# A change to a kernel

A Trainium2 kernel in raw Bass for eight cores. Each change is traced through the code before it is run; then its result is given, and at the end why.

## The reference

~~~python
import jax, jax.numpy as jnp
from jax import lax
import numpy as np
D_MODEL = 2048
BATCH = 1
SEQ = 16384
DEPTH = 1
MIX_WIDTH = D_MODEL
CONV_WIDTH = D_MODEL // 2
ATTN_WIDTH = MIX_WIDTH - CONV_WIDTH
HEAD_DIM = 64
N_HEADS = ATTN_WIDTH // HEAD_DIM
N_KV_HEADS = 2
GQA_GROUP = N_HEADS // N_KV_HEADS
KV_WIDTH = N_KV_HEADS * HEAD_DIM
CONV_KERNEL = 31
WINDOW = 128
BLOCK = 128
ROPE_THETA = 500000.0
ROTARY_DIM = HEAD_DIM // 4
RMS_EPS = 1e-6
LN_EPS = 1e-5
NEG_INF = -1e30
SPLIT_SIZES = (ATTN_WIDTH, KV_WIDTH, KV_WIDTH, ATTN_WIDTH,
               CONV_WIDTH, CONV_WIDTH, CONV_WIDTH)
IN_COLS = sum(SPLIT_SIZES)
SPLIT_POINTS = tuple(int(v) for v in np.cumsum(SPLIT_SIZES)[:-1])
kernel_name = "hymba_conformer_swa_sink_hybrid"
def rms_norm(x, g):
    xf = x.astype(jnp.float32)
    y = xf * lax.rsqrt(jnp.mean(xf * xf, axis=-1, keepdims=True) + RMS_EPS)
    return (y * g.astype(jnp.float32)).astype(x.dtype)
def layer_norm(x, g, b):
    xf = x.astype(jnp.float32)
    mu = jnp.mean(xf, axis=-1, keepdims=True)
    var = jnp.mean(jnp.square(xf - mu), axis=-1, keepdims=True)
    y = (xf - mu) * lax.rsqrt(var + LN_EPS)
    return (y * g.astype(jnp.float32) + b.astype(jnp.float32)).astype(x.dtype)
def rope_cos_sin(positions):
    inv_freq = ROPE_THETA ** (-jnp.arange(0, ROTARY_DIM, 2, dtype=jnp.float32) / ROTARY_DIM)
    ang = positions.astype(jnp.float32)[..., None] * inv_freq
    return jnp.cos(ang)[:, :, None, :], jnp.sin(ang)[:, :, None, :]
def partial_rope(x, cos, sin):
    half = ROTARY_DIM // 2
    cos = cos.astype(x.dtype)
    sin = sin.astype(x.dtype)
    x1 = x[..., :half]
    x2 = x[..., half:ROTARY_DIM]
    return jnp.concatenate([x1 * cos - x2 * sin, x2 * cos + x1 * sin, x[..., ROTARY_DIM:]], axis=-1)
def sliding_window_attention(q, k, v, sinks):
    B, S = q.shape[0], q.shape[1]
    nb = S // BLOCK
    qb = q.reshape(B, nb, BLOCK, N_KV_HEADS, GQA_GROUP, HEAD_DIM)
    kb = k.reshape(B, nb, BLOCK, N_KV_HEADS, HEAD_DIM)
    vb = v.reshape(B, nb, BLOCK, N_KV_HEADS, HEAD_DIM)
    pad = ((0, 0), (1, 0), (0, 0), (0, 0), (0, 0))
    kw = jnp.concatenate([jnp.pad(kb, pad)[:, :-1], kb], axis=2)
    vw = jnp.concatenate([jnp.pad(vb, pad)[:, :-1], vb], axis=2)
    scale = HEAD_DIM ** -0.5
    scores = jnp.einsum('bnqkgd,bnskd->bnkgqs', qb, kw).astype(jnp.float32) * scale
    q_pos = jnp.arange(BLOCK)[:, None] + BLOCK
    k_pos = jnp.arange(2 * BLOCK)[None, :]
    rel = q_pos - k_pos
    band = (rel >= 0) & (rel < WINDOW)
    has_prev = (jnp.arange(nb)[:, None, None] > 0) | (k_pos[None] >= BLOCK)
    mask = band[None] & has_prev
    scores = jnp.where(mask[None, :, None, None], scores, NEG_INF)
    sink = sinks.astype(jnp.float32).reshape(1, 1, N_KV_HEADS, GQA_GROUP, 1, 1)
    m = jnp.maximum(jnp.max(scores, axis=-1, keepdims=True), sink)
    e = jnp.exp(scores - m)
    denom = jnp.sum(e, axis=-1, keepdims=True) + jnp.exp(sink - m)
    probs = (e / denom).astype(v.dtype)
    out = jnp.einsum('bnkgqs,bnskd->bnqkgd', probs, vw)
    return out.reshape(B, S, N_HEADS * HEAD_DIM)
def conformer_conv(val, gate, w_dw, b_dw, ln_g, ln_b, w_pw, b_pw):
    h = val * jax.nn.sigmoid(gate)
    h = lax.conv_general_dilated(
        h, w_dw[:, None, :].astype(h.dtype), window_strides=(1,),
        padding=[(CONV_KERNEL - 1, 0)], dimension_numbers=('NWC', 'WIO', 'NWC'),
        feature_group_count=CONV_WIDTH) + b_dw
    h = jax.nn.silu(layer_norm(h, ln_g, ln_b))
    return h @ w_pw + b_pw
def setup_inputs(seed: int = 0) -> dict:
    key = jax.random.key(seed)
    ks = jax.random.split(key, 16)
    f32 = jnp.float32
    x = jax.random.normal(ks[0], (BATCH, SEQ, D_MODEL), f32)
    positions = jnp.broadcast_to(jnp.arange(SEQ, dtype=jnp.int32), (BATCH, SEQ))
    pre_norm_g = 1.0 + 0.05 * jax.random.normal(ks[1], (DEPTH, D_MODEL), f32)
    w_in = jax.random.normal(ks[2], (DEPTH, D_MODEL, IN_COLS), f32) * D_MODEL ** -0.5
    b_in = 0.02 * jax.random.normal(ks[3], (DEPTH, IN_COLS), f32)
    sinks = jax.random.normal(ks[4], (DEPTH, N_HEADS), f32)
    w_dw = jax.random.normal(ks[5], (DEPTH, CONV_KERNEL, CONV_WIDTH), f32) * CONV_KERNEL ** -0.5
    b_dw = 0.02 * jax.random.normal(ks[6], (DEPTH, CONV_WIDTH), f32)
    conv_ln_g = 1.0 + 0.05 * jax.random.normal(ks[7], (DEPTH, CONV_WIDTH), f32)
    conv_ln_b = 0.02 * jax.random.normal(ks[8], (DEPTH, CONV_WIDTH), f32)
    w_pw = jax.random.normal(ks[9], (DEPTH, CONV_WIDTH, CONV_WIDTH), f32) * CONV_WIDTH ** -0.5
    b_pw = 0.02 * jax.random.normal(ks[10], (DEPTH, CONV_WIDTH), f32)
    w_out = jax.random.normal(ks[11], (DEPTH, MIX_WIDTH, D_MODEL), f32) * MIX_WIDTH ** -0.5
    b_out = 0.02 * jax.random.normal(ks[12], (DEPTH, D_MODEL), f32)
    post_norm_g = 1.0 + 0.05 * jax.random.normal(ks[13], (DEPTH, D_MODEL), f32)
    return {"x": x, "positions": positions, "pre_norm_g": pre_norm_g, "w_in": w_in, "b_in": b_in,
            "sinks": sinks, "w_dw": w_dw, "b_dw": b_dw, "conv_ln_g": conv_ln_g, "conv_ln_b": conv_ln_b,
            "w_pw": w_pw, "b_pw": b_pw, "w_out": w_out, "b_out": b_out, "post_norm_g": post_norm_g}
def reference(x, positions, pre_norm_g, w_in, b_in, sinks, w_dw, b_dw, conv_ln_g, conv_ln_b,
              w_pw, b_pw, w_out, b_out, post_norm_g):
    B, S = x.shape[0], x.shape[1]
    cos, sin = rope_cos_sin(positions)
    for l in range(DEPTH):
        h = rms_norm(x, pre_norm_g[l])
        p = h @ w_in[l] + b_in[l]
        q, k, v, g_attn, glu_val, glu_gate, g_conv = jnp.split(p, SPLIT_POINTS, axis=-1)
        q = partial_rope(q.reshape(B, S, N_HEADS, HEAD_DIM), cos, sin)
        k = partial_rope(k.reshape(B, S, N_KV_HEADS, HEAD_DIM), cos, sin)
        v = v.reshape(B, S, N_KV_HEADS, HEAD_DIM)
        attn = sliding_window_attention(q, k, v, sinks[l]) * jax.nn.silu(g_attn)
        conv = conformer_conv(glu_val, glu_gate, w_dw[l], b_dw[l], conv_ln_g[l], conv_ln_b[l],
                              w_pw[l], b_pw[l]) * jax.nn.silu(g_conv)
        y = jnp.concatenate([attn, conv], axis=-1) @ w_out[l] + b_out[l]
        x = x + rms_norm(y, post_norm_g[l])
    return x
~~~

## The kernel

This version passes the check below. Parts that the changes do not touch are left out, as marked.

~~~python
import contextlib
import numpy as np
import concourse.bass as bass
import concourse.mybir as mybir
from concourse.bass_utils import run_bass_kernel_spmd
F32 = mybir.dt.float32
BF16 = mybir.dt.bfloat16
I32 = mybir.dt.int32
U8 = mybir.dt.uint8
U16 = mybir.dt.uint16
ALU = mybir.AluOpType
AF = mybir.ActivationFunctionType
SELF_SYNC = {'pe': False, 'act': True, 'dve': True, 'pool': True, 'sp': False}
class T:
    __slots__ = ("name", "w", "r")
    def __init__(self, name):
        self.name = name
        self.w = None
        self.r = {}
class _DSem:
    def __init__(self, sem, name):
        self.sem = sem
        self.count = 0
        self.name = name
class _Op:
    __slots__ = ("eng", "fn", "seq", "waits", "marked", "dma", "rank", "kn", "gseq")
    def __init__(self, eng, fn, seq):
        self.eng = eng
        self.fn = fn
        self.seq = seq
        self.waits = []
        self.marked = False
        self.dma = None
        self.rank = 0
        self.kn = None
class Ctx:
    ENGS = ('pe', 'act', 'dve', 'pool', 'sp')
    def __init__(self, nc):
        self.nc = nc
        self.ops = {e: [] for e in self.ENGS}
        self.known = {e: {} for e in self.ENGS}
        self.stack = contextlib.ExitStack()
        self.esem = {}
        self.dsems = []
# ... lines 45 to 57 left out
    def dsem(self, name):
        s = self.stack.enter_context(self.nc.semaphore("ds_" + name))
        d = _DSem(s, name)
        self.dsems.append(d)
        return d
# ... lines 63 to 73 left out
    def _emit(self, E, fn, R, W, dma=None, nowait=False, group=False):
        R = self._flat(R)
        W = self._flat(W)
        deps = []
        if not nowait:
# ... lines 79 to 88 left out
        for d in deps:
            if d[0] == 'eng':
                _, Fe, seq = d
# ... lines 92 to 102 left out
            else:
                _, ds, val = d
# ... lines 105 to 129 left out
    def op(self, E, fn, R=(), W=()):
        return self._emit(E, fn, R, W)
    def dma(self, E, out, in_, ds, R=(), W=(), nowait=False, group=False, **kw):
        return self._emit(E, lambda e: e.dma_start(out=out, in_=in_, **kw), R, W, dma=ds, nowait=nowait, group=group)
    def finish(self, out_sems):
        nc = self.nc
        op = _Op('sp', None, len(self.ops['sp']))
        for ds in out_sems:
            op.waits.append(('dma', ds, ds.count))
# ... lines 139 to 147 left out
        def replay(eng_name):
            def run(e):
                for o in ops[eng_name]:
                    waits = o.waits
                    attach = None
                    if eng_name in ('dve', 'pool') and o.fn is not None and o.dma is None and waits:
# ... lines 154 to 168 left out
                    if o.dma is not None:
                        ins.then_inc(o.dma.sem, 16)
# ... lines 171 to 179 left out
D = 2048
SEQ = 16384
NCORES = 8
TPC = SEQ // NCORES
HALO = 128
SUP = 1024
NSUP = TPC // SUP
NJ = SUP // 128
NTIL = TPC // 128 + 1
INC = 5376
# ... lines 190 to 214 left out
class Buf:
    __slots__ = ("ap", "ts", "off", "nbytes")
    def __init__(self, ap, ts, off, nbytes):
        self.ap = ap
        self.ts = ts
        self.off = off
        self.nbytes = nbytes
def _esz(dt):
    return 2 if dt in (BF16, U16) else (1 if dt == U8 else 4)
def build_program():
    nc = bass.Bass("TRN2", target_bir_lowering=False)
    x_ext = nc.dram_tensor("x_ext", [TPC + HALO, D], F32, kind="ExternalInput").ap()
    pos_t = nc.dram_tensor("pos_t", [128, NTIL], I32, kind="ExternalInput").ap()
    w_in = nc.dram_tensor("w_in", [128, 16 * INC], F32, kind="ExternalInput").ap()
# ... lines 229 to 234 left out
    bqkv_d = nc.dram_tensor("bqkv_bc", [128, 1280], F32, kind="ExternalInput").ap()
    out_d = nc.dram_tensor("out", [TPC, D], F32, kind="ExternalOutput").ap()
    def wv(src, col0, ncols, k0=0, nk=16, kt=16):
        return src[:, col0 * kt + k0 * ncols:col0 * kt + (k0 + nk) * ncols].rearrange("p (k n) -> p k n", n=ncols)
    cx = Ctx(nc)
    with cx:
        O_XT = 9216
        O_MIX = O_XT + 36864
        O_WB = O_MIX + 32768
        O_Y = O_WB + 32768
        O_Z = O_Y + 32768
        O_KV = O_Z + 16384
        O_CV = O_KV + 7168
        O_AT = O_CV + 17920
# ... lines 249 to 251 left out
        def mk(off, shape, dt):
            n = int(np.prod(shape))
            nb = n * _esz(dt)
            assert off % 4 == 0 and off + nb <= ARENA, (off, nb)
            ap = arena[:, off:off + nb].bitcast(dt)
            if len(shape) == 2:
                ap = ap.rearrange("p (a b) -> p a b", b=shape[1])
            elif len(shape) == 3:
                ap = ap.rearrange("p (a b c) -> p a b c", b=shape[1], c=shape[2])
            elif len(shape) == 4:
                ap = ap.rearrange("p (a b c d) -> p a b c d", b=shape[1], c=shape[2], d=shape[3])
            return Buf(ap, BT[off // BLK:(off + nb - 1) // BLK + 1], off, nb)
        class Bump:
            def __init__(self, start, end):
                self.p = start
                self.end = end
# ... lines 268 to 274 left out
        def own(shape, dt, name):
            b_ = bp(shape, dt, align=32)
# ... lines 277 to 289 left out
        kvt = own([3, 128], BF16, "kvt")
# ... lines 291 to 298 left out
        cp = _CP()
# ... lines 300 to 304 left out
        bank = [psum[:, i * 512:(i + 1) * 512] for i in range(8)]
        bank_bf = [b.bitcast(BF16) for b in bank]
        BK = [T(f"bk{i}") for i in range(8)]
        rot = {"list": list(range(8)), "i": 0}
        def nbank():
            L = rot["list"]
            b = L[rot["i"] % len(L)]
            rot["i"] += 1
            return b
        s_c = cx.dsem("const")
        s_c2 = cx.dsem("const2")
        s_c3 = cx.dsem("const3")
        s_wq = [cx.dsem("wq%d" % i) for i in range(4)]
        s_gpre = cx.dsem("gpre")
        s_bqkv = cx.dsem("bqkv")
        s_bkv = cx.dsem("bkv")
        s_gpost = cx.dsem("gpost")
        s_bout = cx.dsem("bout")
        s_x = [cx.dsem("x%d" % i) for i in range(5)]
        s_wb = [cx.dsem("wb0"), cx.dsem("wb1")]
# ... lines 325 to 343 stand in the diff
        kT_t = [T(f"kt{j}") for j in range(9)]
        V = mk(O_KV + 4608, [9, 2, 64], BF16)
        V_t = [T(f"v{j}") for j in range(9)]
        yT = [[mk(O_Y + c * 4096 + h * 2048, [512], F32) for h in range(2)] for c in range(8)]
# ... lines 348 to 352 left out
        pos_i = mk(O_CV, [NTIL], I32)
# ... lines 354 to 360 left out
        def rope_tables():
# ... lines 362 to 386 left out
        def late_consts():
            cx.op('dve', lambda e: e.tensor_copy(out=cst_bf.ap, in_=cp[:, C_MCUR:C_MCUR + 384].rearrange("p (a b) -> p a b", b=128)),
                  R=[cpb_], W=[cst_bf])
            cx.op('dve', lambda e: e.memset(ones_f.ap, 1.0 / 1024), W=[ones_f])
            cx.op('dve', lambda e: e.tensor_scalar(out=bgh.ap, in0=cp[:, C_BGLUG:C_BGLUG + 8], scalar1=0.5, scalar2=None,
                                                   op0=ALU.mult), R=[cpa], W=[bgh])
# ... lines 393 to 403 stand in the diff
            cx.dma('pool', wh.ap, wv(src, col0, 512, 0 if kt == 8 else 8 * h, 8, kt), sems[h], W=[wh])
            return wh
        def p1_bufs(s):
            if s == 0:
# ... lines 408 to 414 stand in the diff
            i = n % len(bufs[0])
            xb = bufs[0][i]
            row = s * SUP + j * 128
            extra = kT_t + V_t if s == 1 and i == 1 else []
            cx.dma('sp', xb.ap, x_ext[row:row + 128, :], s_x[i], R=R, W=[xb] + extra)
        def p1_sq(s, j, n, bufs, junk=None):
            xs, xns, gp = bufs
            xb = xs[n % len(xs)]
            out = junk or xns[n % len(xns)]
            sm = smp[n % 4]
            extra = xt_t[0] if s == 1 and j == 1 else []
            cx.op('act', lambda e: e.activation(out=out.ap, in_=xb.ap, func=AF.Square, accum_out=sm.ap[:, 0:1]),
                  R=[xb], W=[out, sm] + extra)
            cx.op('act', lambda e: e.activation(out=sm.ap[:, 1:2], in_=sm.ap[:, 0:1], func=AF.Sqrt, scale=1.0 / D,
                                                bias=RMS_EPS), R=[sm], W=[sm])
        def p1_n(s, j, n, bufs):
            xs, xns, gp = bufs
            xb = xs[n % len(xs)]
            xn = xns[n % len(xns)]
            sm = smp[n % 4]
            rsb = sm.ap[:, 1:2]
            cx.op('dve', lambda e: e.reciprocal(out=rsb, in_=rsb), R=[sm], W=[sm])
            cx.op('dve', lambda e: e.scalar_tensor_tensor(
                out=xn.ap, in0=xb.ap, scalar=rsb, in1=gp.ap, op0=ALU.mult, op1=ALU.mult),
                R=[xb, sm, gp], W=[xn])
            return xn
# ... lines 441 to 443 left out
        def p1_b(s, j, xn):
            bA, bB = nbank(), nbank()
            for k in range(16):
                bb = bA if k < 8 else bB
                cx.op('pe', lambda e, k=k, bb=bb: e.transpose(
                    out=bank_bf[bb][:, (k % 8) * 128:(k % 8 + 1) * 128],
                    in_=xn.ap[:, k * 128:(k + 1) * 128], identity=ident_bf),
                    R=[xn, cst_bf], W=[BK[bb]])
            xv = (XT0 if s == 0 else XT1).ap
            c0 = xcol(s, j)
# ... lines 454 to 463 stand in the diff
            xv = (XT0 if s == 0 else XT1).ap
            xts = xt_t[s]
            at = Bump(O_CV, O_AT)
            qf = [at([512], F32) for _ in range(2)]
            kvf = [at([256], F32) for _ in range(3)]
            kb2 = [at([2, 2, 64], BF16) for _ in range(3)]
            qb = [at([512], BF16) for _ in range(2)]
            rt1 = [at([8, 2, 8], F32) for _ in range(2)]
            rt2 = [at([8, 2, 8], F32) for _ in range(2)]
            if s == 0:
                KVW = mk(O_Z, [16, 256], BF16)
                bq = mk(O_Z + 8192, [1024], F32)
                bkv = mk(O_Z + 12288, [256], F32)
            else:
                KVW = mk(O_Z, [16, 256], BF16)
                bq = mk(O_XT + 32768, [1024], F32)
# ... lines 480 to 497 left out
            def kv_a(j):
                n = cnt["kv"]
                cnt["kv"] += 1
                kf, kb, r1, r2 = kvf[n % 3], kb2[n % 3], rt1[n % 2], rt2[n % 2]
                c0 = xcol(s, j)
# ... lines 503 to 511 left out
                cx.op('dve', lambda e: e.tensor_copy(
                    out=V.ap[:, j, :, :], in_=kf.ap[:, 128:256].rearrange("p (h d) -> p h d", d=64)),
                    R=[kf], W=[V_t[j]])
                return kb
            def kv_b(j, kb):
                bt = nbank()
                for g in range(2):
                    cx.op('pe', lambda e, g=g: e.transpose(
                        out=bank_bf[bt][:, g * 128:(g + 1) * 128], in_=kb.ap[:, g, :, :].rearrange("p a d -> p (a d)"),
                        identity=ident_bf), R=[kb, cst_bf], W=[BK[bt]])
# ... lines 522 to 543 stand in the diff
                for t in range(4):
                    cx.op('pe', lambda e, t=t: e.transpose(
                        out=bank_bf[bt][:, t * 128:(t + 1) * 128], in_=b_.ap[:, t * 128:(t + 1) * 128],
                        identity=ident_bf), R=[b_, cst_bf], W=[BK[bt]])
                cx.op('act', lambda e: e.copy(
                    out=MIX.ap[:, 4 * g:4 * g + 4, (j - 1) * 128:j * 128],
                    in_=bank_bf[bt][:, 0:512].rearrange("p (t n) -> p t n", n=128)),
                    R=[BK[bt]], W=[mix_t[4 * g + t][j - 1] for t in range(4)])
            lag = []
            def later(f, depth=2):
                lag.append(f)
                while len(lag) > depth - 1:
                    lag.pop(0)()
            def drain():
                while lag:
                    lag.pop(0)()
            rot["list"] = list(range(8))
            if s == 0:
                bufs = p1_bufs(0)
# ... lines 563 to 582 stand in the diff
                cx.op('dve', lambda e: e.memset(onesr.ap, 1.0), W=[onesr])
                cx.op('dve', lambda e: e.tensor_copy(out=idn.ap, in_=cp[:, C_ID:C_ID + 128]), R=[cpa], W=[idn])
                gpq = [mk(gp.off + n * 2048, [512], F32) for n in range(4)]
                for n in range(4):
                    cx.op('pe', lambda e, n=n: e.matmul(
                        out=bank[n], lhsT=onesr.ap[0:1, :], rhs=grow.ap[0:1, n * 512:(n + 1) * 512],
                        start=True, stop=True), R=[onesr, grow], W=[BK[n]])
                    cx.op('dve', lambda e, n=n: e.tensor_copy(
                        out=gpq[n].ap, in_=bank[n]), R=[BK[n]], W=[gpq[n]])
# ... lines 592 to 619 stand in the diff
                late_consts()
                for jj in order:
                    kb = kv_a(jj)
# ... lines 623 to 635 stand in the diff
            wga = [wload(w_in, 1280), None]
            for j in range(1, 9):
                b_ = q_a(1, j, wq1)
# ... lines 639 to 644 stand in the diff
                    c0 = xcol(s, 1) + t2 * 512
                    for k in range(16):
                        cx.op('pe', lambda e, k=k, b=b, c0=c0, c=c: e.matmul(
                            out=bank[b], lhsT=wga[c // 4].ap[:, k, (c % 4) * 128:(c % 4 + 1) * 128],
                            rhs=xv[:, k, c0:c0 + 512], start=(k == 0), stop=(k == 15)),
                            R=[wga[c // 4]] + xts[1 + 4 * t2:5 + 4 * t2], W=[BK[b]])
                    cx.op('act', lambda e, b=b, t2=t2, c=c: e.activation(
                        out=gateA[c].ap[:, t2 * 512:(t2 + 1) * 512], in_=bank[b], func=AF.Silu,
                        bias=cp[:, C_BGA + c:C_BGA + c + 1]), R=[BK[b], cpa], W=[gateA[c]])
                if c == 3:
                    wgl = [wload(w_in, 2304), None, None, None]
# ... lines 656 to 666 left out
            if s == 0:
                GRP = [(96, 0, 352), (448, 352, 352), (800, 704, 352)]
            else:
                GRP = [(0, 32, 352), (352, 384, 352), (704, 736, 320)]
            cnt["glu"] = 0
            cnt["y"] = 0
            def glu_group(c, gi):
                st, h0, n = GRP[gi]
                wbuf = wgl[c // 2]
                o = (c % 2) * 256
                hg = hglu[c % 2]
                t_lo = (st // 128) if s == 0 else 1 + st // 128
                t_hi = ((st + n - 1) // 128) if s == 0 else 1 + (st + n - 1) // 128
                RX = xts[t_lo:t_hi + 1]
                u = ub[cnt["glu"] % 2]
                v = vb[cnt["glu"] % 2]
                cnt["glu"] += 1
                bv = nbank()
# ... lines 685 to 691 stand in the diff
                bg = nbank()
# ... lines 693 to 699 stand in the diff
                cx.op('dve', lambda e: e.scalar_tensor_tensor(
                    out=hg.ap[:, h0:h0 + n], in0=u.ap[:, 0:n], scalar=1.0, in1=v.ap[:, 0:n], op0=ALU.add, op1=ALU.mult),
                    R=[u, v], W=[hg])
            def glu_fin(c):
                hg = hglu[c % 2]
                if s == 0:
                    cx.op('dve', lambda e: e.tensor_scalar(
                        out=hg.ap[:, 0:32], in0=hg.ap[:, 0:32], scalar1=cp[:, C_FLAG:C_FLAG + 1], scalar2=None,
# ... lines 708 to 753 left out
            def att_s(ui):
                g, j = units[ui]
                st = ast[ui % 3]
# ... lines 757 to 782 left out
            def att_e(ui):
                st, eu = ast[ui % 3], eb[ui % 2]
# ... lines 785 to 791 left out
            def att_n(ui):
                st, eu, pu = ast[ui % 3], eb[ui % 2], pn[ui % 2]
# ... lines 794 to 831 left out
            def tick():
                n = tk["n"]
                tk["n"] += 1
                for lag_, f in ((5, att_o), (4, att_t), (2, att_n), (1, att_e), (0, att_s)):
                    if (n - lag_) >= 0 and (n - lag_) % 2 == 0 and (n - lag_) // 2 < 16:
                        f((n - lag_) // 2)
# ... lines 838 to 864 stand in the diff
            def gconv(c):
                for t2 in range(2):
                    b = nbank()
                    c0 = xcol(s, 1) + t2 * 512
                    for k in range(16):
# ... lines 870 to 876 stand in the diff
            gconv(0)
            tick()
            gconv(1)
            tick()
            conv_taps(7, 0)
            conv_taps(7, 1)
            tick()
# ... lines 884 to 963 left out
            wslot["n"] += 1
            wo[3] = [(w3[k // 8], k % 8) for k in range(16)]
            yf = [mk(O_Z + i * 8192, [D], F32) for i in range(2)]
            gpost = mk(O_KV + 8192, [D], F32)
            bout = mk(O_KV + 16384, [D], F32)
            more = s + 1 < NSUP
# ... lines 970 to 982 stand in the diff
                b = nbank()
                y = yf[y_of[j]]
                for k in range(16):
                    cx.op('pe', lambda e, k=k: e.matmul(
                        out=bank[b], lhsT=MIX.ap[:, k, j * 128:(j + 1) * 128], rhs=wo[n][k][0].ap[:, wo[n][k][1], :],
                        start=(k == 0), stop=(k == 15)), R=[wo[n][k][0], mix_t[k][j]], W=[BK[b]])
                cx.op('dve', lambda e: e.tensor_tensor(
                    out=y.ap[:, n * 512:(n + 1) * 512], in0=bank[b], in1=bout.ap[:, n * 512:(n + 1) * 512], op=ALU.add),
                    R=[BK[b], bout], W=[y])
# ... lines 992 to 1001 stand in the diff
                r_out = s * SUP + j * 128
                cx.op('act', lambda e: e.activation(
                    out=MIX.ap[:, :, j * 128:(j + 1) * 128], in_=y.ap.rearrange("p (k n) -> p k n", n=128), func=AF.Square,
# ... lines 1005 to 1021 stand in the diff
                zq = [mk(O_XT + i * 2048, [512], F32) for i in range(4)]
                junk = mk(O_XT + 8192, [512], F32)
                sm = smb[2 + j % 2]
                r_out = s * SUP + j * 128
                for n in range(4):
                    b = nbank()
# ... lines 1028 to 1037 left out
                    cx.op('dve', lambda e, n=n: e.tensor_tensor(
                        out=zq[n].ap, in0=yq[n].ap, in1=gpost.ap[:, n * 512:(n + 1) * 512], op=ALU.mult),
                        R=[yq[n], gpost], W=[zq[n]] + (xts if n == 0 else []))
                cx.op('dve', lambda e: e.tensor_reduce(out=sm.ap[:, 0:1], in_=sml.ap[:, 0:4], axis=mybir.AxisListType.X,
                                                       op=ALU.add), R=[sml], W=[sm])
                cx.op('act', lambda e: e.activation(out=sm.ap[:, 1:2], in_=sm.ap[:, 0:1], func=AF.Sqrt, scale=1.0 / D,
                                                    bias=RMS_EPS), R=[sm], W=[sm])
                cx.op('dve', lambda e: e.reciprocal(out=sm.ap[:, 1:2], in_=sm.ap[:, 1:2]), R=[sm], W=[sm])
                for n in range(4):
                    cx.op('dve', lambda e, n=n: e.scalar_tensor_tensor(
# ... lines 1048 to 1071 stand in the diff
                o_mm(j, n)
                k = calls["n"]
                calls["n"] += 1
                if not more:
                    return
                if k == 3:
                    pend[1] = p1_a(1, 1, 0, bufs)
# ... lines 1079 to 1089 stand in the diff
            for j, n in ((0, 0), (1, 0), (0, 1), (1, 1), (0, 2), (0, 3)):
                o_call(j, n)
            o_fin(0)
            o_call(1, 2)
            o_call(1, 3)
            o_fin(1)
            for j in range(2, 5 if more else 6):
                for n in range(4):
                    o_call(j, n)
                o_fin(j)
            if more:
                wslot["n"] = 1
                o_call(5, 2)
# ... lines 1103 to 1109 stand in the diff
                for j in (5, 6, 7):
                    o_call(j, 0)
                    o_call(j, 1)
                    o_fin(j)
                assert not pend
                KV1 = mk(O_Z, [16, 256], BF16)
                cx.dma('pool', KV1.ap, wv(w_in, 1024, 256), s_kvw, W=[KV1])
# ... lines 1117 to 1126 left out
def _host_inputs(x, positions, pre_norm_g, w_in, b_in, sinks, w_dw, b_dw, conv_ln_g, conv_ln_b,
# ... lines 1128 to 1138 left out
    w_in_c = w_in0[:, np.array(cols)]
    def chunks(w, sizes):
        kt = w.shape[0] // 128
        parts, c0 = [], 0
        for n in sizes:
# ... lines 1144 to 1150 stand in the diff
        return np.ascontiguousarray(np.broadcast_to(np.asarray(v, f32).reshape(1, n), (128, n)))
    gpre = bc(np.asarray(pre_norm_g)[0], D)
    gpost = bc(np.asarray(post_norm_g)[0], D)
    boutb = bc(np.asarray(b_out)[0], D)
# ... lines 1155 to 1209 left out
~~~

## The check

Each version is built for the chip and then run in the instruction-level simulator with its race detector on. The run must end, and the outputs must be finite and agree with the reference within bounds. A version can fail by a data race, a semaphore race, a deadlock, NaN or inf, wrong values, a read of memory that it has not written, or a refusal by the build. The simulator fills memory that was never written with NaN and refuses most reads of bytes that still belong to an earlier tile.

## Change 1, to the kernel above

~~~diff
--- before.py
+++ after.py
@@ -325,19 +325,27 @@
         s_kvw = cx.dsem("kvw")
         s_wo = [cx.dsem("wo0"), cx.dsem("wo1")]
         s_o = [cx.dsem("o%d" % i) for i in range(3)]
-        s_x4 = [cx.dsem("x4%d" % i) for i in range(3)]
+        s_x4 = cx.dsem("xr4")
         s_rs = cx.dsem("rs")
+        s_wh = [[cx.dsem("wh%d%d" % (i, h)) for h in range(2)] for i in range(2)]
+        s_cp = cx.dsem("cp")
         s_pw = [cx.dsem("pw%d" % i) for i in range(2)]
         s_w3 = [cx.dsem("w3%d" % i) for i in range(2)]
         s_oq = [cx.dsem("oq%d" % i) for i in range(4)]
         XT0 = mk(O_XT, [16, 1152], BF16)
         XT1 = mk(O_XT, [16, 1024], BF16)
-        xt_t = [[T(f"xt{s}_{j}") for j in range(9)] for s in range(2)]
+        class Pair:
+            def __init__(self, name):
+                self.a = T(name + "a")
+                self.b = T(name + "b")
+                self.ts = [self.a, self.b]
+        xt_t = [[Pair(f"xt{s}_{j}") for j in range(9)] for s in range(2)]
         def xcol(s, j):
             return j * 128 if s == 0 else (j - 1) * 128
         MIX = mk(O_MIX, [16, SUP], BF16)
         mix_t = [[T(f"mx{k}_{j}") for j in range(NJ)] for k in range(16)]
         mixc = [mk(O_MIX + k * 2048, [SUP], BF16) for k in range(16)]
+        WQ0 = mk(O_WB, [2, 16, 256], BF16).ap
         WBUF = [mk(O_WB + i * 16384, [16, 512], BF16) for i in range(2)]
         WO = [mk(O_Y + i * 16384, [16, 512], BF16) for i in range(2)]
         kT = mk(O_KV, [2, 1152], BF16)
@@ -393,11 +401,23 @@
             cx.op('dve', lambda e: e.tensor_scalar(out=nsink.ap, in0=cp[:, C_SINK:C_SINK + 16], scalar1=-1.0, scalar2=None,
                                                    op0=ALU.mult), R=[cpa], W=[nsink])
         wslot = {"n": 0}
+        class Wt:
+            def __init__(self, ap, h):
+                self.ap = ap
+                self.h = h
+                self.ts = h[0].ts if h[0] is h[1] else h[0].ts + h[1].ts
+        def wload2(src, col0, h):
+            i = wslot["n"] % 2
+            wh = mk(O_WB + i * 16384 + h * 8192, [8, 512], BF16)
+            cx.dma('pool', wh.ap, wv(src, col0, 512, 8 * h, 8), s_wh[i][h], W=[wh])
+            if h:
+                wslot["n"] += 1
+                return Wt(WBUF[i].ap, [mk(O_WB + i * 16384, [8, 512], BF16), wh])
         def wload(src, col0):
             i = wslot["n"] % 2
             wslot["n"] += 1
             cx.dma('pool', WBUF[i].ap, wv(src, col0, 512), s_wb[i], W=[WBUF[i]])
-            return WBUF[i]
+            return Wt(WBUF[i].ap, [WBUF[i], WBUF[i]])
         def wload_half(src, col0, h, kt, sems):
             i = wslot["n"] % 2
             wh = mk(O_WB + i * 16384 + h * 8192, [8, 512], BF16)
@@ -408,7 +428,7 @@
                 xs = [mk(O_Y + i * 8192, [D], F32) for i in range(3)] + [mk(O_MIX + 16384 + i * 8192, [D], F32) for i in range(2)]
                 xns = [mk(O_Y + 24576 + i * 4096, [D], BF16) for i in range(2)]
             else:
-                xs = [mk(O_AT + 8192, [D], F32), mk(O_KV, [D], F32)]
+                xs = [mk(O_AT + 8192, [D], F32), mk(O_KV, [D], F32), mk(O_AT, [D], F32)]
                 xns = [mk(O_XT + 32768, [D], BF16)]
             return xs, xns, mk(O_AT + 16384, [D], F32)
         def p1_load(s, j, n, bufs, R=()):
@@ -454,10 +474,11 @@
             extra = xt_t[0] if s == 1 and j == 1 else []
             cx.op('act', lambda e: e.copy(
                 out=xv[:, 0:8, c0:c0 + 128],
-                in_=bank_bf[bA].rearrange("p (k n) -> p k n", n=128)), R=[BK[bA]], W=[xt_t[s][j]] + extra)
+                in_=bank_bf[bA].rearrange("p (k n) -> p k n", n=128)), R=[BK[bA]], W=[xt_t[s][j].a] + extra)
             cx.op('dve', lambda e: e.tensor_copy(
                 out=xv[:, 8:16, c0:c0 + 128],
-                in_=bank_bf[bB].rearrange("p (k n) -> p k n", n=128)), R=[BK[bB]], W=[xt_t[s][j]] + extra)
+                in_=bank_bf[bB].rearrange("p (k n) -> p k n", n=128)), R=[BK[bB]], W=[xt_t[s][j].b] + extra)
+        out_t = [T("out%d" % i) for i in range(NSUP * NJ)]
         nxt = {}
         def superblock(s):
             row0 = s * SUP
@@ -522,22 +543,33 @@
                 cx.op('act', lambda e: e.copy(
                     out=kT.ap[:, :, j * 128:(j + 1) * 128],
                     in_=bank_bf[bt][:, 0:256].rearrange("p (g n) -> p g n", n=128)), R=[BK[bt]], W=[kT_t[j]])
-            def q_a(g, j, wq, wqk=None):
-                wqk = wqk or [wq] * 4
+            def q_h(b, j, wp, h):
+                c0 = xcol(s, j)
+                for k in range(16):
+                    cx.op('pe', lambda e, k=k: e.matmul(
+                        out=bank[b][:, h * 256:(h + 1) * 256], lhsT=xv[:, k, c0:c0 + 128], rhs=WQ0[:, h, k, :],
+                        start=(k == 0), stop=(k == 15)), R=[wp[h][k // 8], xts[j]], W=[BK[b]])
+            def q_a(g, j, wq, done=None, E='dve'):
                 n = cnt["q"]
                 cnt["q"] += 1
                 f, b_, r1, r2 = qf[n % 2], qb[n % 2], rt1[n % 2], rt2[n % 2]
                 c0 = xcol(s, j)
-                b = nbank()
-                for k in range(16):
-                    cx.op('pe', lambda e, k=k: e.matmul(
-                        out=bank[b], lhsT=xv[:, k, c0:c0 + 128], rhs=wq.ap[:, k, :],
-                        start=(k == 0), stop=(k == 15)), R=[wqk[k // 4], xts[j]], W=[BK[b]])
+                b = nbank() if done is None else done
+                if done is None:
+                    for k in range(16):
+                        if g == 0:
+                            cx.op('pe', lambda e, k=k: e.matmul(
+                                out=bank[b].rearrange("p (h n) -> p h n", h=2), lhsT=xv[:, k, c0:c0 + 128], rhs=WQ0[:, :, k, :],
+                                start=(k == 0), stop=(k == 15)), R=[wq[0][k // 8], wq[1][k // 8], xts[j]], W=[BK[b]])
+                        else:
+                            cx.op('pe', lambda e, k=k: e.matmul(
+                                out=bank[b], lhsT=xv[:, k, c0:c0 + 128], rhs=wq.ap[:, k, :],
+                                start=(k == 0), stop=(k == 15)), R=[wq, xts[j]], W=[BK[b]])
                 cx.op('dve', lambda e: e.tensor_tensor(
                     out=f.ap, in0=bank[b], in1=bq.ap[:, g * 512:(g + 1) * 512], op=ALU.add),
                     R=[BK[b], bq], W=[f])
                 rope(f.ap.rearrange("p (h d) -> p h d", d=64), b_.ap.rearrange("p (h d) -> p h d", d=64),
-                     8, s * 8 + j, r1, r2, [f], [b_], *(('pool', 'pool') if wqk[0] is not wq else ()))
+                     8, s * 8 + j, r1, r2, [f], [b_], *(('pool', 'pool') if E == 'pool' else ()))
                 return b_
             def q_b(g, j, b_):
                 bt = nbank()
@@ -563,20 +595,19 @@
                 gp = bufs[2]
                 order = [1, 2, 3, 4, 5, 6, 7, 8, 0]
                 grow = mk(O_AT, [D], F32)
-                wq0 = WBUF[0]
                 wslot["n"] = 1
-                wqk = [mk(O_WB + i * 4096, [4, 512], BF16) for i in range(4)]
+                wq0 = [[mk(O_WB + h * 8192 + q * 4096, [8, 256], BF16) for q in range(2)] for h in range(2)]
                 cx.dma('sp', grow.ap[0:1, :], gpre_d[0:1, :], s_gpre, W=[grow], nowait=True)
+                cx.dma('sp', pos_i.ap, pos_t, s_c2, W=[pos_i], nowait=True)
                 cx.dma('sp', cpa.ap, cpack_d[:, 0:NCA], s_c, W=[cpa], nowait=True)
                 p1_load(0, order[0], 0, bufs)
-                p1_load(0, order[1], 1, bufs)
                 for i in range(4):
-                    cx.dma('pool', wqk[i].ap, wv(w_in, 0, 512, 4 * i, 4), s_wq[i], W=[wqk[i]])
-                cx.dma('sp', pos_i.ap, pos_t, s_c2, W=[pos_i], nowait=True)
-                cx.dma('sp', bq.ap, bqkv_d[:, 0:1024], s_bqkv, R=[wqk[0]], W=[bq])
-                p1_load(0, order[2], 2, bufs, R=[wqk[1]])
+                    cx.dma('pool', wq0[i // 2][i % 2].ap, wv(w_in, 256 * (i // 2), 256, 8 * (i % 2), 8), s_wq[i], W=[wq0[i // 2][i % 2]])
+                p1_load(0, order[1], 1, bufs, R=[wq0[0][0]])
+                cx.dma('sp', bq.ap, bqkv_d[:, 0:1024], s_bqkv, R=[wq0[0][1]], W=[bq])
+                p1_load(0, order[2], 2, bufs, R=[wq0[1][0]])
+                p1_load(0, order[3], 3, bufs, R=[wq0[1][1]])
                 cx.dma('sp', cpb_.ap, cpack_d[:, NCA:NCP], s_c3, W=[cpb_])
-                p1_load(0, order[3], 3, bufs, R=[wqk[3]])
                 p1_load(0, order[4], 4, bufs)
                 cx.dma('sp', bkv.ap, bqkv_d[:, 1024:1280], s_bkv, W=[bkv])
                 onesr = mk(O_AT + 8192, [128], F32)
@@ -592,28 +623,46 @@
                 rot["i"] = 4
                 junk = mk(O_AT + 12288, [D], BF16)
                 xns = {}
+                rope_tables()
+                def qstep(n, done=None):
+                    j = order[n]
+                    b_ = q_a(0, j, wq0, done, 'pool')
+                    return lambda: q_b(0, j, b_)
                 p1_sq(0, order[0], 0, bufs, junk)
                 xns[0] = p1_n(0, order[0], 0, bufs)
                 p1_b(0, order[0], xns[0])
                 p1_sq(0, order[1], 1, bufs, junk)
-                rope_tables()
                 xns[1] = p1_n(0, order[1], 1, bufs)
+                b0, b1 = nbank(), nbank()
+                q_h(b0, order[0], wq0, 0)
+                p1_b(0, order[1], xns[1])
                 p1_sq(0, order[2], 2, bufs, junk)
                 for n in (5, 6):
                     p1_load(0, order[n], n, bufs)
-                for n, j in enumerate(order):
+                q_h(b1, order[1], wq0, 0)
+                q_h(b0, order[0], wq0, 1)
+                f0 = qstep(0, b0)
+                xns[2] = p1_n(0, order[2], 2, bufs)
+                p1_sq(0, order[3], 3, bufs, junk)
+                later(f0)
+                q_h(b1, order[1], wq0, 1)
+                f1 = qstep(1, b1)
+                p1_b(0, order[2], xns[2])
+                xns[3] = p1_n(0, order[3], 3, bufs)
+                p1_load(0, order[7], 7, bufs)
+                p1_load(0, order[8], 8, bufs)
+                p1_sq(0, order[4], 4, bufs, junk)
+                later(f1)
+                for n in range(2, 9):
                     if n + 1 < 9:
                         p1_b(0, order[n + 1], xns[n + 1])
                     if n + 2 < 9:
                         xns[n + 2] = p1_n(0, order[n + 2], n + 2, bufs)
-                    if n + 7 < 9:
-                        p1_load(0, order[n + 7], n + 7, bufs)
-                    if j > 0:
-                        b_ = q_a(0, j, wq0, wqk)
+                    fq = qstep(n) if order[n] > 0 else None
                     if n + 3 < 9:
                         p1_sq(0, order[n + 3], n + 3, bufs, junk)
-                    if j > 0:
-                        later(lambda j=j, b_=b_: q_b(0, j, b_))
+                    if fq:
+                        later(fq)
                     if n == 3:
                         cx.dma('pool', KVW.ap, wv(w_in, 1024, 256), s_kvw, W=[KVW])
                         wq1 = wload(w_in, 512)
@@ -623,13 +672,13 @@
                     later(lambda jj=jj, kb=kb: kv_b(jj, kb))
             else:
                 wq0, wq1 = nxt["wq"]
-                cx.op('act', lambda e: e.copy(out=kT.ap[:, :, 0:128], in_=kvt.ap[:, 0:2, :]), R=[kvt], W=[kT] + kT_t)
-                cx.op('dve', lambda e: e.tensor_copy(out=V.ap[:, 0, :, :], in_=kvt.ap[:, 2, :].rearrange("p (g d) -> p g d", d=64)),
-                      R=[kvt], W=[V] + V_t)
                 for j in range(1, 9):
                     b_ = q_a(0, j, wq0)
                     later(lambda j=j, b_=b_: q_b(0, j, b_))
                 cx.dma('sp', bkv.ap, bqkv_d[:, 1024:1280], s_bkv, W=[bkv])
+                cx.op('act', lambda e: e.copy(out=kT.ap[:, :, 0:128], in_=kvt.ap[:, 0:2, :]), R=[kvt], W=[kT] + kT_t)
+                cx.op('dve', lambda e: e.tensor_copy(out=V.ap[:, 0, :, :], in_=kvt.ap[:, 2, :].rearrange("p (g d) -> p g d", d=64)),
+                      R=[kvt], W=[V] + V_t)
                 for j in range(1, 9):
                     kb = kv_a(j)
                     later(lambda j=j, kb=kb: kv_b(j, kb))
@@ -639,6 +688,9 @@
                 later(lambda j=j, b_=b_: q_b(1, j, b_))
             drain()
             wga[1] = wload(w_in, 1792)
+            for j in range(NJ if s + 1 < NSUP else NJ - 1):
+                cx.dma('sp', out_d[row0 + j * 128:row0 + (j + 1) * 128, :], x_ext[row0 + HALO + j * 128:row0 + HALO + (j + 1) * 128, :],
+                       s_cp, R=[MIX], W=[out_t[s * NJ + j]], group=True)
             for c in range(8):
                 for t2 in range(2):
                     b = nbank()
@@ -685,7 +737,7 @@
                 for k in range(16):
                     cx.op('pe', lambda e, k=k: e.matmul(
                         out=bank[bv][:, 0:n], lhsT=wbuf.ap[:, k, o:o + 128],
-                        rhs=xv[:, k, st:st + n], start=(k == 0), stop=(k == 15)), R=[wbuf] + RX, W=[BK[bv]])
+                        rhs=xv[:, k, st:st + n], start=(k == 0), stop=(k == 15)), R=[wbuf.h[k // 8]] + RX, W=[BK[bv]])
                 cx.op('act', lambda e: e.activation(
                     out=v.ap[:, 0:n], in_=bank[bv][:, 0:n], func=AF.Identity,
                     bias=cp[:, C_BGLUV + c:C_BGLUV + c + 1]), R=[BK[bv], cpa], W=[v])
@@ -693,7 +745,7 @@
                 for k in range(16):
                     cx.op('pe', lambda e, k=k: e.matmul(
                         out=bank[bg][:, 0:n], lhsT=wbuf.ap[:, k, o + 128:o + 256],
-                        rhs=xv[:, k, st:st + n], start=(k == 0), stop=(k == 15)), R=[wbuf] + RX, W=[BK[bg]])
+                        rhs=xv[:, k, st:st + n], start=(k == 0), stop=(k == 15)), R=[wbuf.h[k // 8]] + RX, W=[BK[bg]])
                 cx.op('act', lambda e: e.activation(
                     out=u.ap[:, 0:n], in_=bank[bg][:, 0:n], func=AF.Tanh, scale=0.5,
                     bias=bgh.ap[:, c:c + 1]), R=[BK[bg], bgh], W=[u])
@@ -838,27 +890,24 @@
             wgc = [None, None]
             tick()
             for c in range(8):
-                if c == 2:
-                    wgl[2] = wload(w_in, 2304 + 1024)
-                if c == 4:
-                    wgl[3] = wload(w_in, 2304 + 1536)
-                if c == 6:
-                    wgc[0] = wload(w_in, 4352)
                 glu_group(c, 0)
                 tick()
                 glu_group(c, 1)
-                if len(GRP) == 3:
-                    tick()
-                    glu_group(c, 2)
+                if c >= 2:
+                    w_ = wload2(w_in, (3328, 3840, 4352)[(c - 2) // 2], c % 2)
+                    if c == 3:
+                        wgl[2] = w_
+                    elif c == 5:
+                        wgl[3] = w_
+                    elif c == 7:
+                        wgc[0] = w_
+                tick()
+                glu_group(c, 2)
                 glu_fin(c)
                 tick()
                 if c > 0:
                     conv_taps(c - 1, 0)
-                    if len(GRP) == 2:
-                        tick()
                     conv_taps(c - 1, 1)
-                elif len(GRP) == 2:
-                    tick()
                 conv_shuffle(c)
                 tick()
             wgc[1] = wload(w_in, 4864)
@@ -870,7 +919,7 @@
                         cx.op('pe', lambda e, k=k, b=b, c0=c0: e.matmul(
                             out=bank[b], lhsT=wgc[c // 4].ap[:, k, (c % 4) * 128:(c % 4 + 1) * 128],
                             rhs=xv[:, k, c0:c0 + 512], start=(k == 0), stop=(k == 15)),
-                            R=[wgc[c // 4]] + xts[1 + 4 * t2:5 + 4 * t2], W=[BK[b]])
+                            R=[wgc[c // 4].h[k // 8]] + xts[1 + 4 * t2:5 + 4 * t2], W=[BK[b]])
                     cx.op('act', lambda e, b=b, t2=t2: e.activation(
                         out=mixc[8 + c].ap[:, t2 * 512:(t2 + 1) * 512], in_=bank[b], func=AF.Silu,
                         bias=cp[:, C_BGC + c:C_BGC + c + 1]), R=[BK[b], cpa], W=[mixc[8 + c]])
@@ -970,13 +1019,9 @@
             if more:
                 yf.append(mk(O_AT + 16384, [D], F32))
                 y_of = [0, 1, 0, 1, 0, 1, 0, 2]
-                xr0 = mk(O_AT, [D], F32)
-                xr_of = [xr0] * 6 + [mk(O_KV, [D], F32), mk(O_AT + 8192, [D], F32)]
-                sx_of = [0] * 6 + [2, 1]
             else:
                 y_of = [0, 1] * 4
-                xr_of = [mk(O_AT, [D], F32), mk(O_AT + 8192, [D], F32)] * 4
-                sx_of = [0, 1] * 4
+            xr_of = {7: mk(O_AT, [D], F32)}
             cx.dma('sp', bout.ap, bout_d, s_bout, W=[bout])
             cx.dma('sp', gpost.ap, gpost_d, s_gpost, W=[gpost])
             def o_mm(j, n):
@@ -992,10 +1037,9 @@
             def o_load(j):
                 r_in = row0 + HALO + j * 128
                 xr = xr_of[j]
-                cx.dma('sp', xr.ap, x_ext[r_in:r_in + 128, :], s_x4[sx_of[j]], W=[xr])
+                cx.dma('sp', xr.ap, x_ext[r_in:r_in + 128, :], s_x4, W=[xr])
             def o_fin(j):
                 y = yf[y_of[j]]
-                xr = xr_of[j]
                 sm = smb[2 + j % 2]
                 ssb = sm.ap[:, 0:1]
                 rsb = sm.ap[:, 1:2]
@@ -1005,17 +1049,10 @@
                     accum_out=ssb), R=[y], W=[sm] + [mix_t[k][j] for k in range(16)])
                 cx.op('act', lambda e: e.activation(out=rsb, in_=ssb, func=AF.Sqrt, scale=1.0 / D, bias=RMS_EPS),
                       R=[sm], W=[sm])
-                cx.op('dve', lambda e: e.tensor_tensor(out=y.ap, in0=y.ap, in1=gpost.ap, op=ALU.mult),
-                      R=[y, gpost], W=[y])
                 cx.op('dve', lambda e: e.reciprocal(out=rsb, in_=rsb), R=[sm], W=[sm])
                 cx.op('dve', lambda e: e.scalar_tensor_tensor(
-                    out=y.ap, in0=y.ap, scalar=rsb, in1=xr.ap, op0=ALU.mult, op1=ALU.add), R=[y, sm, xr], W=[y])
-                cx.dma('pool', out_d[r_out:r_out + 128, :], y.ap, s_o[y_of[j]], R=[y])
-                if not more:
-                    if j + 2 < NJ:
-                        o_load(j + 2)
-                elif j < 5:
-                    o_load(j + 1)
+                    out=y.ap, in0=y.ap, scalar=rsb, in1=gpost.ap, op0=ALU.mult, op1=ALU.mult), R=[y, sm, gpost], W=[y])
+                cx.dma('pool', out_d[r_out:r_out + 128, :], y.ap, s_o[y_of[j]], R=[y], W=[out_t[s * NJ + j]], accum_op=ALU.add)
             def o_last(j):
                 xr = xr_of[j]
                 yq = [mk(yf[y_of[j]].off + i * 2048, [512], F32) for i in range(4)]
@@ -1048,24 +1085,24 @@
                         out=zq[n].ap, in0=zq[n].ap, scalar=sm.ap[:, 1:2], in1=xr.ap[:, n * 512:(n + 1) * 512],
                         op0=ALU.mult, op1=ALU.add), R=[zq[n], sm, xr], W=[zq[n]])
                     cx.dma('sp', out_d[r_out:r_out + 128, n * 512:(n + 1) * 512], zq[n].ap, s_oq[n], R=[zq[n]])
-            o_load(0)
             if more:
                 bufs = p1_bufs(1)
                 cx.dma('sp', bufs[2].ap, gpre_d, s_gpre, R=[w2], W=[bufs[2]])
-            if not more:
-                o_load(1)
+            else:
+                o_load(7)
             pend = {}
             if more:
                 p1_load(1, 1, 0, bufs)
                 p1_load(1, 2, 1, bufs)
+                p1_load(1, 3, 2, bufs)
             def p1_step(t):
                 if not more or t > 8:
                     return
                 p1_b(1, t, pend.pop(t))
-                if t + 2 < 9:
-                    p1_load(1, t + 2, t + 1, bufs)
                 if t + 1 < 9:
                     pend[t + 1] = p1_a(1, t + 1, t, bufs)
+                if t + 3 < 9:
+                    p1_load(1, t + 3, t + 2, bufs)
             calls = {"n": 0}
             PB = [6, 8, 11, 13, 16, 18, 20, 22]
             def o_call(j, n):
@@ -1079,11 +1116,7 @@
                 if k in PB:
                     t = 1 + PB.index(k)
                     p1_step(t)
-                    if t == 6:
-                        o_load(7)
-                    elif t == 7:
-                        o_load(6)
-                    elif t == 8:
+                    if t == 8:
                         cx.dma('sp', bq1.ap, bqkv_d[:, 0:1024], s_bqkv, W=[bq1])
             if more:
                 bq1 = mk(O_XT + 32768, [1024], F32)
@@ -1103,7 +1136,12 @@
                 o_call(5, 3)
                 o_call(6, 2)
                 o_call(7, 2)
-                nxt["wq"] = [wload(w_in, 0)]
+                q0p = [[mk(O_WB + h * 8192 + q * 4096, [8, 256], BF16) for q in range(2)] for h in range(2)]
+                for h in range(2):
+                    hb = mk(O_WB + h * 8192, [16, 256], BF16)
+                    cx.dma('pool', hb.ap, wv(w_in, 256 * h, 256), s_wq[h], W=[hb])
+                wslot["n"] = 2
+                nxt["wq"] = [q0p]
                 o_call(6, 3)
                 o_call(7, 3)
                 nxt["wq"].append(wload(w_in, 512))
@@ -1144,7 +1182,7 @@
             parts.append(w[:, c0:c0 + n].reshape(kt, 128, n).transpose(1, 0, 2).reshape(128, kt * n))
             c0 += n
         return np.ascontiguousarray(np.concatenate(parts, axis=1))
-    w_in_p = chunks(w_in_c, [512, 512, 256] + [512] * 8)
+    w_in_p = chunks(w_in_c, [256, 256, 512, 256] + [512] * 8)
     w_out0 = chunks(np.asarray(w_out, f32)[0], [512] * 4)
     w_pw0 = chunks(np.asarray(w_pw, f32)[0], [512] * 2)
     def bc(v, n):
~~~

### Trace

1. Hunks in order.
 - Semaphores: `s_x4` becomes one; `s_wh` and `s_cp` are added. `xt_t` entries become `Pair`. `WQ0` views O_WB..+16384.
 - `Wt` and `wload2` are added; `wload` returns `Wt`.
 - `p1_bufs(1)` gains a third x buffer at O_AT.
 - `p1_b`: act writes `.a`, dve writes `.b`. `out_t` is added.
 - `q_h` is added and `q_a` reads `WQ0` for g 0.
 - Superblock 0's prologue is reordered, with wq0 as four [8, 256] pieces.
 - Superblock 1: the `kvt` copies move after the q loop. x_ext is copied to out_d on sp.
 - glu and gconv read `wbuf.h[k // 8]`; loads of 3328, 3840 and 4352 come in halves.
 - The output step drops `xr`, multiplies by gpost, and stores with `accum_op=ALU.add`.
 - `p1_step` prefetches one block deeper.
 - At the end of superblock 0, two `hb` loads replace `wload(w_in, 0)`.
 - Host chunks start 256, 256, 512, 256.

2. Weight layout. Widths sum to 256+256+512+256+4096 = 5376 = INC. `wv(w_in, 256*h, 256, 8*q, 8)` starts at element 4096h + 2048q, inside chunk h. Column 512 starts the third chunk and 1024 the KV chunk. Each piece is 8·256·2 = 4096 bytes at O_WB + 8192h + 4096q, matching `WQ0[:, h, k, :]`. The layout agrees in superblock 0.

3. Is a bank lost in the new prologue? `rot["i"] = 4`: p1_b(0) takes 4 and 5; b0 = 6, b1 = 7; p1_b(1) takes 0 and 1; p1_b(2) takes 2 and 3. No allocation hits 6 or 7 before the dve add is emitted. `q_h(b0, .., 1)` starts a second group in bank 6 and clears its bits. The Trainium skill (PSUM) says `first_mm` clears bits and not data, and group h=0 had issued all 16 matmuls. The half sums survive.

4. Rotation of x, xn and sm. p1_n(2) writes xns[0] after p1_b(0) is emitted; p1_n(3) writes xns[1] after p1_b(1). Load 7 goes to x slot 2 after p1_n(2), load 8 to slot 3 after p1_n(3). sq(4) reuses smp[0] after p1_n(0). At n=2, q_a writes qb[0], and `later(f1)` has already emitted f0, its reader. The last trip has order[8] = 0 and no q step. Nothing is overtaken.

5. `Pair`: do act and dve still respect old readers of XT0? At s=1, j=1 both writes carry `xt_t[0]`, and later blocks follow on the same engines. Consumers name `xts[j]`, which holds both parts. Both `Pair` and `Wt` offer `.ts`; `_flat` is left out.

6. Superblock 1 x buffers. Load n=3 goes to slot 0 at t=1, after p1_a(1, 1, 0) read it. Load n=7 goes to slot 1 at t=5, after n=4 was read at t=4. Slot 1 is still O_KV, which the `i == 1` extra names. The kvt copies are emitted after every x read there and before kv_a, so kT and V receive them in time.

7. glu loads, superblock 0. Starting at n=1: wq1 takes slot 1, wga slots 0 and 1, wgl[0] slot 0. The load of wgl[1] is left out and by count takes slot 1. `wload2` at c=2 and c=3 fills slot 0, last read at c=1; c=4 and 5 fill slot 1, last read at c=3; c=6 and 7 fill slot 0, last read at c=5. The return value is used only at odd c, where it is not None. `GRP` has three entries for both s, so the tick count is unchanged.

8. Output copies. Eight copies raise `s_cp` to 128 in superblock 0; seven more reach 240. The accumulate names `W=[out_t[...]]`, so pool must wait for the copy. The Trainium skill (DMA) warns that two DMAs in flight on one semaphore do not tell which has landed. What `group=True` waits for is left out. If it is the count at the wait's emission, 128 covers all eight. Could superblock 1's copies help meet that 128? The sp queue reaches them past the bq1 load, which follows PE transposes emitted behind output matmuls; those matmuls' dve adds reuse y and wait for o_fin(0)'s store, issued after the pool wait. That closes it under this reading of `group`. The add is issued from pool, where the skill places accumulating DMA. Row 7 of superblock 1 has no copy and is stored whole by `o_last(7)` with `xr_of[7]` loaded by `o_load(7)`. The arithmetic is y·rs·gpost + x, as in the reference.

9. The q weights for superblock 1. `wslot["n"] = 1` stands before `o_call(5, 2)`. Formerly `wload(w_in, 0)` took i = 1 % 2 = 1 and left n = 2, and `wload(w_in, 512)` took i = 0: two different slots. Now `hb = mk(O_WB + h * 8192, [16, 256], BF16)` fills O_WB..O_WB+16384, which is slot 0. Then `wslot["n"] = 2`. Which slot does `nxt["wq"].append(wload(w_in, 512))` take? i = 2 % 2 = 0, so it writes `WBUF[0]`, also O_WB..O_WB+16384. `o_call` touches no `wslot`, so nothing between changes n.

10. Is there a reader of `WQ0` between the two loads? Only o_call(6, 3) and o_call(7, 3) stand there; q_a(0, j) of superblock 1 comes after. The second load therefore replaces both halves before any q read. The dependence through the shared blocks orders the DMAs and the PE reads, so there is no race. In superblock 1, `q_a(0, j, wq0)` reads `WQ0[:, :, k, :]`, but the bytes are columns 512..1023 in [16, 512] order. At k=0, h=0 it reads the first 256 columns of wq1's k=0; at k=1, h=0 it gets the second 256 columns of wq1's k=0. Queries of group 0 are a scramble of another weight block, finite and wrong, for all eight blocks of that superblock.

11. A second effect of `hb` in slot 0: the old order loaded slot 1 after o_call(7, 2) and slot 0 only after o_call(7, 3). That indicates wo[3] lives in slot 0; its load lines are left out. If so, o_call(6, 3) and o_call(7, 3) multiply by q weights, and output columns 1536..2047 of blocks 6 and 7 in superblock 0 are wrong as well.

12. Weighing. Step 9 rests wholly on printed lines and holds on every schedule. It corrupts group 0's attention for 1024 of 2048 rows per core, and nothing in it makes NaN or leaves bytes unwritten. The `group` wait of step 8 is the only possible earlier fault, and it rests on unseen lines. The forecast is a completed run with finite values that disagree with the reference.

Verdict before the run: it gives wrong values (chance of passing: 4 in 100).

### Result

The version gave wrong values.

~~~text
output 0 (1, 16384, 2048): relative error 1.993e-01 (under 2e-2 is asked for); farthest at (0, 9127, 2034): -5.890142917633057 for 1.9775331020355225
~~~

## Trying a fix

Steps 9 to 11 found it. Row 9127 is core 4's local row 935, block 7 of superblock 0, and column 2034 lies in 1536..2047: step 11's likely wo[3] overwrite. One repair puts wq1 in slot 1, then `hb` in slot 0 after o_call(7, 3).

~~~diff
--- before.py
+++ after.py
@@ -1137,13 +1137,12 @@
                 o_call(6, 2)
                 o_call(7, 2)
+                wq1n = wload(w_in, 512)
+                o_call(6, 3)
+                o_call(7, 3)
                 q0p = [[mk(O_WB + h * 8192 + q * 4096, [8, 256], BF16) for q in range(2)] for h in range(2)]
                 for h in range(2):
                     hb = mk(O_WB + h * 8192, [16, 256], BF16)
                     cx.dma('pool', hb.ap, wv(w_in, 256 * h, 256), s_wq[h], W=[hb])
-                wslot["n"] = 2
-                nxt["wq"] = [q0p]
-                o_call(6, 3)
-                o_call(7, 3)
-                nxt["wq"].append(wload(w_in, 512))
+                nxt["wq"] = [q0p, wq1n]
                 for j in (5, 6, 7):
                     o_call(j, 0)
~~~

The load of column 512 takes slot 1 after the last use of wo[2] and leaves n at 2; `hb` fills slot 0 after the last use of wo[3]. Superblock 1 then puts wga in slots 0 and 1, as superblock 0 does, each after its q reads. The left-out loads are assumed to count by parity. The remaining risk is a second fault hidden by the first, such as the unseen `group` wait; a pass is likely. Chance of passing: 89 in 100.

The patched version passed the check.

The pass confirms both weight placements in the simulator; the patched version was not run on a chip. The patch cures the fault. The q load no longer overlaps `o_call(6, 3)` and `o_call(7, 3)`; wq1's load takes that place. Loading and viewing superblock 1's q weights in slot 1 should also do, by the printed slot counts, but was not run. The forecast's parity of left-out loads, and the cause's likely home of wo[3], remain inferences.

## Why change 1 failed

The rule comes from the code: tracking orders accesses to bytes but does not keep contents for a reader emitted after an overwrite. Before the change, each load took the slot that `wslot` gave it, slot 1 after `o_call(7, 2)` and slot 0 after `o_call(7, 3)`, and `q_a` read the buffer that `wload` returned. Properly ordered writes and reads would give a chip the same wrong numbers.

The trace in hindsight. Steps 9 and 10 decided it from printed lines, and their slot and byte arithmetic recounts correctly. Step 11 rested on the unprinted load of `wo[3]`; the element reported as farthest makes its inference very likely, though the trace had left it conditional. The message does not separate the two shares, and the patched version removes both at once. Step 8's doubt about `group=True` rested on left-out lines; the later pass in the simulator settles nothing about the chip.

To carry over. When a weight load is moved to a fixed slot beside a rotating slot counter, recompute the counter for the next load and list every matmul emitted after the load that still needs the slot's old contents.
